# A change to a kernel

A Trainium2 kernel in Tile. Each change is traced through the code before it is run; then its result is given, and at the end why.

## The inputs

From the reference program:

~~~python
D_MODEL = 1024
BATCH = 1
SEQ = 256
DEPTH = 2
GRID_W = 64
CTX_LEN = 256
HEAD_DIM = 64
N_HEADS = D_MODEL // 128
N_KV_HEADS = N_HEADS // 4
GQA_GROUP = N_HEADS // N_KV_HEADS
ATTN_WIDTH = N_HEADS * HEAD_DIM
KV_WIDTH = N_KV_HEADS * HEAD_DIM
WINDOW = 128
BLOCK = 128
ROPE_THETA = 10000.0
HYENA_ORDER = 2
HYENA_WIDTH = D_MODEL // 4
SHORT_CONV = 3
FILTER_BANDS = 16
FILTER_EMB = 2 * FILTER_BANDS + 1
FILTER_HIDDEN = 64
DECAY_TARGET = 1e-2
FAST_DECAY_PCT = 0.3
SLOW_DECAY_PCT = 1.5
FNET_WIDTH = D_MODEL // 4
FNET_GROUPS = 4
FNET_GROUP_DIM = FNET_WIDTH // FNET_GROUPS
N_BRANCHES = 3
Q_END = ATTN_WIDTH
K_END = Q_END + KV_WIDTH
V_END = K_END + KV_WIDTH
HY_END = V_END + (HYENA_ORDER + 1) * HYENA_WIDTH
FN_END = HY_END + FNET_WIDTH
IN_WIDTH = FN_END + N_BRANCHES * D_MODEL
D_FF = 256 * ((8 * D_MODEL // 3 + 255) // 256)
N_EXPERTS = 8
TOP_K = 2
EPS = 1e-6
kernel_name = "hybrid_dit_swa_hyena_fnet_moe"
~~~

The reference program's inputs, by name, type and shape:

~~~text
x: float32 [1, 256, 1024]
c: float32 [1, 1024]
ctx: float32 [1, 256, 1024]
c_ctx: float32 [1024]
w_ada: float32 [2, 1024, 6144]
b_ada: float32 [2, 6144]
norm1_g: float32 [2, 1024]
norm2_g: float32 [2, 1024]
w_in: float32 [2, 1024, 4864]
q_norm_g: float32 [2, 64]
k_norm_g: float32 [2, 64]
attn_sink: float32 [2, 8]
hy_conv_w: float32 [2, 3, 1, 768]
hy_conv_b: float32 [2, 768]
hy_filt_w1: float32 [2, 33, 64]
hy_filt_b1: float32 [2, 64]
hy_filt_freq1: float32 [2, 64]
hy_filt_w2: float32 [2, 64, 64]
hy_filt_b2: float32 [2, 64]
hy_filt_freq2: float32 [2, 64]
hy_filt_w3: float32 [2, 64, 1024]
hy_bias: float32 [2, 2, 256]
w_proj_attn: float32 [2, 512, 1024]
w_proj_hyena: float32 [2, 256, 1024]
w_proj_fnet: float32 [2, 256, 1024]
w_out: float32 [2, 1024, 1024]
ffn_w_gate: float32 [1, 1024, 2816]
ffn_w_up: float32 [1, 1024, 2816]
ffn_w_down: float32 [1, 2816, 1024]
moe_router: float32 [1, 1024, 8]
moe_w_gate: float32 [1, 8, 1024, 2816]
moe_w_up: float32 [1, 8, 1024, 2816]
moe_w_down: float32 [1, 8, 2816, 1024]
~~~

## The kernel

This version passes the check below. Parts that the changes do not touch are left out, as marked.

~~~python
import itertools
import math
from contextlib import ExitStack, contextmanager
import numpy as np
import concourse.bass as bass
import concourse.tile as tile
from concourse import mybir
F32 = mybir.dt.float32
F32R = mybir.dt.float32r
BF16 = mybir.dt.bfloat16
I32 = mybir.dt.int32
AF = mybir.ActivationFunctionType
OP = mybir.AluOpType
AX = mybir.AxisListType
D = 1024
# ... lines 16 to 19 left out
E = 8
# ... lines 21 to 39 left out
class Run:
# ... lines 41 to 43 left out
        self.before = None
        self.count = 0
        self.live = 0
        self.last = None
    def item(self, chunks, mms, evac, same=False):
# ... lines 49 to 66 left out
    def load(self, c):
        c["get"] = self.b.chunk(*c["src"])
        self.live += 1
    def ahead(self):
        for ch, _, _ in self.items:
            for c in ch:
                if c["get"] is None:
                    if self.live >= 3:
                        return
                    self.load(c)
    def go(self):
        self.ahead()
        while self.items:
            ch, mms, evac = self.items[0]
            for c in ch:
                if c["get"] is None:
                    self.load(c)
# ... lines 84 to 97 left out
class Builder:
# ... lines 99 to 103 left out
    def pool(self, name, bufs=1, **kw):
# ... lines 105 to 114 left out
        return self.psum.tile([128, 512], F32, name=self.lab + "mm", tag="mm", bufs=3)
    def ax(self):
        return self.psum.tile([128, 512], F32, name=self.lab + "ax", tag="ax", bufs=4)
    def copy(self, out, in_):
        self.nc.scalar.activation(out, in_, AF.Copy)
    def split(self, src, hi, lo):
        nc = self.nc
        return nc.scalar.activation(hi, src, AF.Copy), nc.vector.tensor_tensor(lo, src, hi.bitcast(F32), OP.subtract)
    def halves(self, t, n):
        hi, lo = self.V(F32R), self.V(F32R)
# ... lines 125 to 131 left out
    def ring(self):
        if self.extra:
            self.turn += 1
        raw, hl = (self.stream, 4), (self.stream, 3)
        if self.extra:
            if self.turn % (4 + XRAW) >= 4:
                raw = self.extra, XRAW
            if self.turn % (3 + XHL) >= 3:
                hl = self.extra, XHL
        return raw, hl
    def raw(self):
        return self.stream.tile([128, 1024], F32, name="raw", tag="raw", bufs=4)
    def next(self, src, nk):
        return self.ready.pop(0) if self.ready else self.chunk(src, nk)
    def chunk(self, src, nk, cols=512):
        n = nk * cols
        (rp, nraw), (pool, nhl) = self.ring()
        raw = rp.tile([128, 1024], F32, name="raw", tag="raw", bufs=nraw)
        dma = self.dma = self.nc.sync.dma_start(raw[:, :n], src)
        if self.last_dma is not None:
            self.order(dma, self.last_dma)
        hi = pool.tile([128, 1024], F32R, name="whi", tag="whi", bufs=nhl)
        lo = pool.tile([128, 1024], F32R, name="wlo", tag="wlo", bufs=nhl)
# ... lines 155 to 157 left out
        def get(k, c0, c1):
            s = slice(k * cols + c0, k * cols + c1)
# ... lines 160 to 225 left out
                st["ps"] = self.psum.tile([128, 512], F32, name="ad", tag="ad", bufs=1)
# ... lines 227 to 236 left out
                nc.tensor.matmul(st["ps"][32 * j:32 * j + 32, :], self.cs[:, k, :],
                                 raw[j % 2], start=(k == 0), stop=(k == KD - 1),
                                 tile_position=(0, 32 * j), skip_group_check=True)
# ... lines 240 to 279 left out
        ps = self.ax()
# ... lines 281 to 294 left out
    def prenorm(self, half):
        bc = self.rstd(half)
        for k in range(KD):
            if not half:
                self.xr.append(self.W())
            c = slice(256 * half, 256 * half + 256)
            self.nc.vector.tensor_tensor(self.xr[k][:, c], self.xT[k][:, c], bc[:, :256], OP.mult)
    def modulate(self, l, i, half, k, f):
        nc = self.nc
        hi, lo = self.hslices(half)[k]
        sh = 0 if i == 0 else 24
        A, b = self.A[l][i][:, half, k:k + 1], self.mod[l][:, half, sh + k:sh + k + 1]
        nc.scalar.activation(hi, f, AF.Identity, bias=b, scale=A)
        nc.vector.tensor_scalar(f, f, A, b, OP.mult, OP.add)
        return lo, f, hi.bitcast(F32), OP.subtract
    def norm(self, l, i, halves):
        nc = self.nc
        for half in halves:
            bc = self.rstd(half)
            late = None
            for k in range(KD):
# ... lines 316 to 318 left out
                if late:
                    nc.vector.tensor_tensor(*late)
                late = new
            nc.vector.tensor_tensor(*late)
# ... lines 323 to 327 left out
    def group_K(self, chunks, rhs, cols, evac, pool, ntile=4):
        ps = [pool() for _ in range(ntile)]
        tot = sum(c[1] for c in chunks)
        k0 = 0
        for ci, (src, nk) in enumerate(chunks):
            get = self.next(src, nk)
            last = ci == len(chunks) - 1
            order = [(t, k) for t in range(ntile) for k in range(nk)] if last else \
                [(t, k) for k in range(nk) for t in range(ntile)]
            for t, k in order:
# ... lines 338 to 343 left out
        ps = pool()
# ... lines 345 to 348 left out
    def group_R(self, srcs, rhs, halves, evac):
        w = []
        for ap in srcs:
# ... lines 352 to 357 left out
        for half in range(halves):
            c = slice(256 * half, 256 * half + 256)
            ps = [self.any() for _ in range(4)]
            order = [(t, k) for k in range(n - 1) for t in range(4)] + [(t, n - 1) for t in range(4)]
            for t, k in order:
                s = slice(128 * t, 128 * t + 128)
# ... lines 364 to 369 left out
    def order(self, ins, after):
        if after is not None:
            self.tc.add_manual_dep(ins.ins, after.ins.name, mybir.DependencyInfo(
                mybir.DependencyClass.NoSync, mybir.DependencyReason.DATA), reason="order")
    @contextmanager
    def in_order(self):
# ... lines 376 to 379 left out
        for i in bb.instructions[n:]:
            e = last.get(i.engine)
            if e is not None:
                self.tc.add_manual_dep(i, e.name, mybir.DependencyInfo(
                    mybir.DependencyClass.NoSync, mybir.DependencyReason.DATA), reason="order")
# ... lines 385 to 392 left out
        ps = self.ax()
# ... lines 394 to 431 left out
    def spec_loads(self):
# ... lines 433 to 439 left out
        for l in range(2):
            bias = self.W()
            nc.gpsimd.dma_start(bias, a["hy_bias"][l:l + 1, :].to_broadcast([128, 512]))
            self.spec_in.append((w3, dec, bias))
    def spectrum(self, l, Fm, F2, tabs):
        nc, a = self.nc, self.a
        w3, dec, bias = self.spec_in[l]
        S, Df, acc = [], [], None
        for tt in range(2):
# ... lines 449 to 466 left out
            for op, lst in ((OP.add, S), (OP.subtract, Df)):
# ... lines 468 to 476 left out
        for i, (fc, src, wb) in enumerate(((0, S, 1), (128, S, 1), (-1, Df, 0), (384, Df, 0), (-2, S, 1))):
# ... lines 478 to 482 left out
            if wb:
                nc.gpsimd.tensor_tensor(tabs[i], tabs[i], bias, OP.add)
# ... lines 485 to 504 left out
        for tt in range(2):
# ... lines 506 to 513 left out
    def long_conv(self, z, tabs, o, S, Fm):
# ... lines 515 to 528 left out
        def times(p, ps):
# ... lines 530 to 532 left out
            for q, a, b, op in ((0, ta, tbm, OP.subtract), (1, tbm, td, OP.add)):
# ... lines 534 to 554 left out
        out, ps, ts = [], [], []
# ... lines 556 to 571 left out
        for ps in pz:
# ... lines 573 to 581 left out
        for ps in pg:
# ... lines 583 to 605 left out
    def fnet(self, u, S, CB, CL, out):
        hi, lo = [[self.V(F32R) for _ in range(2)] for _ in range(2)]
        last = None
        for i in range(S):
# ... lines 610 to 635 left out
            def last(ps=ps, d=slice(256 * i, 256 * i + 256)):
# ... lines 637 to 658 left out
    def head_norm(self, q):
# ... lines 660 to 662 left out
        ss = self.small.tile([128, 8], F32, name="ss", tag="ss", bufs=4)
        nc.vector.reduce_sum(ss, sq.rearrange("p (h d) -> p h d", d=HD), axis=AX.X)
        nc.vector.tensor_scalar(ss, ss, 1.0 / HD, EPS, OP.mult, OP.add)
        r = self.rsqrt(ss, 8)
# ... lines 667 to 713 left out
        of = self.W()
# ... lines 715 to 740 left out
    def attend(self, l, j, g, hp, kts, QT, KT, VV, oT):
# ... lines 742 to 765 left out
        for h in range(2):
            p = self.W()
            ex = nc.scalar.activation(p[:, :n], sc[h][:, :n], AF.Exp, bias=ng[:, h:h + 1],
                                      accum_out=sm[:, h:h + 1])
            self.order(ex, self.last_sig)
            P.append(p)
        self.last_exp = nc.scalar.activation(es, es, AF.Exp)
        self.order(self.last_exp, self.last_sig)
# ... lines 774 to 777 left out
        for h in range(2):
# ... lines 779 to 782 left out
            nc.vector.scalar_tensor_tensor(lo[:, :n], f, r, hi[:, :n].bitcast(F32), OP.mult, OP.subtract)
# ... lines 784 to 810 left out
        r = slice(64 * g, 64 * g + 64)
        d = slice(128 * j, 128 * j + 128)
        self.split(po[r, :256].rearrange("p (i t) -> p i t", i=2), oT[0][r, 2 * hp:2 * hp + 2, d], oT[1][r, 2 * hp:2 * hp + 2, d])
        yield
    def mixers(self, l):
# ... lines 816 to 873 left out
        def kv(j0):
            def ev(ps):
                p3 = ps.rearrange("p (j c) -> p j c", j=2)
                d = slice(128 * j0, 128 * j0 + 256)
# ... lines 878 to 890 left out
        raw = []
# ... lines 892 to 896 left out
        def gate(t, b):
            def ev(ps):
# ... lines 899 to 903 left out
                else:
                    self.last_sig = nc.scalar.activation(g, ps[:, :n], AF.Sigmoid)
                    self.order(self.last_sig, self.last_exp)
            tile(a["w_inT"][l, 4 + 3 * t + b], ev)
        def sigmoids():
            for g in raw:
                self.last_sig = nc.scalar.activation(g, g, AF.Sigmoid)
                self.order(self.last_sig, self.last_exp)
# ... lines 912 to 962 left out
        run.before = launch
# ... lines 964 to 975 left out
        run.before = None
# ... lines 977 to 982 left out
        for x in range(3):
            run.keep((a["w_out0"][l, x], 2))
# ... lines 985 to 989 left out
        for t in range(KD):
            c = slice(256 * (t % 4), 256 * (t % 4) + 256)
# ... lines 992 to 995 left out
    def out0(self, m):
# ... lines 997 to 1007 left out
        def evo0(d, ps):
            for s in range(2):
                evo(d, ps[:, 256 * s:256 * s + 256], slice(256 * s, 256 * s + 256), s)
        self.group_K([(a["w_out0"][0, x], 2) for x in range(4)], lambda k: m[k], 512, evo0, self.any)
        self.group_R([a["w_out1"][k] for k in range(KD)], lambda k, c: (m[k][0][:, c], m[k][1][:, c]), 2,
                     lambda t, ps, c, half: evo(4 + t, ps, c, half))
    def ffn(self):
# ... lines 1015 to 1018 left out
        for f0, f1 in ((0, 6), (6, 11)):
            act = []
            spare = [b[:, 512 * i:512 * i + 512] for b in (self.big(F32R), self.big(F32R)) for i in range(4)]
            for fg in range(f0, f1):
                sil = {}
                def ev(t, ps, c, half=0):
                    w = c.stop - c.start
                    if t < 2:
                        if half == 0:
                            sil[t] = self.W()
                            act.append(tuple(spare.pop() if spare else self.W(F32R) for _ in range(2)))
                        nc.scalar.activation(sil[t][:, c], ps[:, :w], AF.Silu)
                    else:
                        s, o = sil[t - 2], act[2 * (fg - f0) + t - 2]
                        nc.vector.tensor_tensor(s[:, c], s[:, c], ps[:, :w], OP.mult)
                        self.split(s[:, c], o[0][:, c], o[1][:, c])
                if fg == 0:
                    self.group_R([a["ffn_gu0"][k] for k in range(KD)], lambda k, c: (hh[k][:, c], hl[k][:, c]), 2, ev)
                else:
                    for t in range(4):
                        self.tile_T(a["ffn_gu"][4 * (fg - 1) + t], rhs, 512, lambda ps: ev(t, ps, slice(0, 512)), self.any)
                        self.fill(1)
            nk = 2 * (f1 - f0)
            def evd(d, ps, c, half):
                nc.vector.scalar_tensor_tensor(self.xT[d][:, c], ps[:, :256], self.mod[0][:, half, 40 + d:41 + d],
                                               self.xT[d][:, c], OP.mult, OP.add)
                if f1 == 11:
                    self.sumsq_add(d, c)
            def evd2(d, ps):
                for s in range(2):
                    evd(d, ps[:, 256 * s:256 * s + 256], slice(256 * s, 256 * s + 256), s)
            for gi in range(2):
                if f1 == 11 and gi == 1:
                    self.group_R([a["ffn_d"][gi, :, 2 * f0 + k, :] for k in range(nk)],
                                 lambda k, c: (act[k][0][:, c], act[k][1][:, c]), 2,
                                 lambda t, ps, c, half: evd(4 * gi + t, ps, c, half))
                else:
                    ch = [(a["ffn_d"][gi, :, 2 * f0 + k:2 * f0 + k + 2, :], 2) for k in range(0, nk, 2)]
                    self.group_K(ch, lambda k: act[k], 512, lambda t, ps: evd2(4 * gi + t, ps), self.any)
                self.fill(2)
        self.fill(99)
    def router_consts(self):
        nc, a = self.nc, self.a
        A, sh = self.A[1][1][:, 0, :], self.mod[1][:, 0, 24:32]
        sm = self.moe1
        wr = self.wr
        self.wa = sm.tile([128, KD, E], F32, name="wa")
        nc.vector.tensor_tensor(self.wa, wr, A[:, :, None].to_broadcast([128, KD, E]), OP.mult)
        self.lg0 = sm.tile([128, E], F32, name="lg0")
        self.arow = self.tmp.tile([128, D], F32, name="arow")
        ps = self.ax()
        for k in range(KD):
            nc.tensor.matmul(ps[:, :E], sh[:, k:k + 1].to_broadcast([128, 128]), wr[:, k, :], start=(k == 0), stop=(k == KD - 1))
        self.copy(self.lg0, ps[:, :E])
        for q in range(2):
            ps = self.ax()
            for k in range(4):
                nc.tensor.transpose(ps[:, 128 * k:128 * k + 128], A[:, 4 * q + k:4 * q + k + 1].to_broadcast([128, 128]),
                                    self.ident)
            self.copy(self.arow[:, 512 * q:512 * q + 512], ps)
    def out1(self, m):
        nc, a = self.nc, self.a
        sm = self.moe1
        ss = sm.tile([128, 3, 2], F32, name="ss2")
        xa = [self.tmp.tile([128, D], F32, name=f"xa{tt}") for tt in range(2)]
        self.hr = [[sm.tile([128, D], F32R, name=f"hr{tt}{y}") for y in range(2)] for tt in range(2)]
        lgp = []
        todo = []
        rows = {}
        def flush():
            while todo:
                d = todo.pop(0)
                if d == 0:
                    lgp.extend([self.psum.tile([128, 512], F32, name="ad", tag="ad", bufs=1), self.ax()])
                q, t = divmod(d, 4)
                for tt in range(2):
                    if t == 0:
                        rows[q, tt] = self.any()
                    nc.tensor.transpose(rows[q, tt][:, 128 * t:128 * t + 128], self.xT[d][:, 128 * tt:128 * tt + 128], self.ident)
                for tt in range(2):
                    nc.tensor.matmul(lgp[tt][:, :E], self.xT[d][:, 128 * tt:128 * tt + 128], self.wa[:, d, :],
                                     start=(d == 0), stop=(d == KD - 1))
                for i, tq, c in ((0, (0, 3), slice(0, 512)), (1, (1, 2), slice(0, 384)), (2, (1, 3), slice(384, 512))):
                    if (q, t) == tq:
                        for tt in range(2):
                            nc.scalar.activation(self.hr[tt][0][:, c], rows[q, tt][:, c], AF.Square, accum_out=ss[:, i, tt:tt + 1])
# ... lines 1105 to 1122 stand in the diff
                gets.append(self.next(srcs[len(gets)], 2))
# ... lines 1124 to 1130 stand in the diff
                for k, t in order:
                    self.mm3(ps[t][:, :256], get(k, t * 128, t * 128 + 128), m[2 * x + k],
                             start=(x == 0 and k == 0), stop=(x == 3 and k == 1))
                    if x == 3 and k == 1:
                        flush()
                        d = 4 * q + t
                        nc.vector.scalar_tensor_tensor(self.xT[d][:, :256], ps[t][:, :256], self.mod[1][:, 0, 16 + d:17 + d],
                                                       self.xT[d][:, :256], OP.mult, OP.add)
                        todo.append(d)
                if x == 0:
                    flush()
                if (q, x) == (0, 1):
                    self.router_consts()
        flush()
        self.ready = gets[8:]
        y = self.rsqrt(v, 2)
        lg = sm.tile([128, 2, E], F32, name="lg")
        for tt in range(2):
# ... lines 1149 to 1154 stand in the diff
        nc.vector.tensor_tensor(m0, a1, a0, OP.is_gt)
        nc.vector.tensor_tensor(m1, a1, a0, OP.is_equal)
        nc.vector.tensor_tensor(m1, m1, self.low8[:, None].to_broadcast([128, 2, E, E]), OP.mult)
        nc.vector.tensor_tensor(m0, m0, m1, OP.add)
        rk = sm.tile([128, 2, E], F32, name="rk")
        nc.vector.reduce_sum(rk, m0, axis=AX.X)
        sel = sm.tile([128, 2, E], BF16, name="sel")
        nc.vector.tensor_scalar(sel, rk, 2.0, None, OP.is_lt)
        pp = self.ax()
        self.cnt = sm.tile([128, 2], F32, name="cnt")
        nc.tensor.matmul(pp[:, 0:8], self.ltrib, sel[:, 0, :], start=True, stop=True)
        nc.tensor.matmul(pp[:, 8:16], self.onesb, sel[:, 0, :], start=True, stop=False)
        nc.tensor.matmul(pp[:, 8:16], self.ltrib, sel[:, 1, :], start=False, stop=True)
# ... lines 1168 to 1190 stand in the diff
        return self.nc.vector.tensor_tensor(self.P[:, :, e0:e0 + 2, :], self.iota[:, None, None, :].to_broadcast([128, 2, 2, 128]),
                                            self.posm[:, :, e0:e0 + 2, None].to_broadcast([128, 2, 2, 128]), OP.is_equal)
    def weigh(self):
        nc, sm = self.nc, self.moe1
        self.comb = sm.tile([128, 2, 2, E], F32R, name="comb")
        f = sm.tile([128, 3, 2, E], F32, name="f01")
        v = sm.tile([128, 6, 2], F32, name="v01")
        for i in range(2):
            nc.vector.tensor_scalar(f[:, i], self.rk, float(i), None, OP.is_equal)
# ... lines 1200 to 1206 stand in the diff
        for i in range(2):
            nc.vector.tensor_tensor(f[:, i], f[:, i], v[:, 5 - i, :, None].to_broadcast([128, 2, E]), OP.mult)
        nc.vector.tensor_tensor(f[:, 2], f[:, 0], f[:, 1], OP.add)
        self.split(f[:, 2], self.comb[:, 0], self.comb[:, 1])
        self.cnti = sm.tile([128, 1], I32, name="cnti")
        nc.vector.tensor_copy(self.cnti, self.cnt[:, 0:1])
    def slots(self, P, ne, then=None):
        nc = self.nc
        xe = [[], []]
        n = 128 * ne
        pss = []
        for d in range(KD):
            if d % 3 == 0:
                pss = [self.ax() for _ in range(min(3, KD - d))]
                for y in range(2):
                    for i, ps in enumerate(pss):
                        for tt in range(2):
                            c = 128 * (d + i)
                            nc.tensor.matmul(ps[:, :n], self.hr[tt][y][:, c:c + 128], P[tt],
                                             start=(tt == 0 and y == 0), stop=(tt == 1 and y == 1))
# ... lines 1227 to 1234 stand in the diff
                then(d)
        return xe
    def scatter_side(self, P, comb):
        nc = self.nc
        PT = self.moe.tile([128, 256], F32R, name="PT", tag="PT", bufs=2)
        w = self.moe.tile([128, 1], F32, name="wsl", tag="wsl", bufs=2)
        ps = self.ax()
        for tt in range(2):
            nc.tensor.matmul(ps[:, 128 * tt:128 * tt + 128], P[tt], self.identr, start=True, stop=True)
        for tt in range(2):
            for y in range(2):
                nc.tensor.matmul(ps[:, 256:258], P[tt], comb(y, tt), start=(tt == 0 and y == 0), stop=(tt == 1 and y == 1))
        self.copy(PT, ps[:, 0:256])
        nc.vector.tensor_copy(w, ps[:, 256:257])
        return PT, w
    def expert(self, gu, dn, xe, off, PT, w, then=None):
        nc = self.nc
        aT = self.moe.tile([128, NFK, 2, 128], F32R, name="aT", tag="aT", bufs=1)
        for fg in range(NFG):
            ps = self.mm()
            for x in range(4):
                get = self.next(gu(fg, x), 2)
                for k in range(2):
                    kk = 2 * x + k
                    s = slice(off, off + 128)
                    self.mm3(ps, (xe[0][kk][:, s], xe[1][kk][:, s]), get(k, 0, 512), start=(kk == 0), stop=(kk == 7))
            t = self.moe.tile([128, 256], F32, name="act", tag="act", bufs=2)
            nc.scalar.activation(t, ps[:, 0:256], AF.Silu)
            nc.vector.tensor_tensor(t, t, ps[:, 256:512], OP.mult)
            pt = self.ax()
            for i in range(2):
                nc.tensor.transpose(pt[:, 128 * i:128 * i + 128], t[:, 128 * i:128 * i + 128], self.ident)
            p3 = pt[:, 0:256].rearrange("p (i c) -> p i c", i=2)
            self.split(p3, aT[:, 2 * fg:2 * fg + 2, 0, :], aT[:, 2 * fg:2 * fg + 2, 1, :])
        for gi in range(2):
            if gi and then:
                then()
            ps = self.mm()
            for k in range(0, NFK, 2):
                get = self.chunk(dn(gi, k), 2)
                for q in range(2):
                    kk = k + q
                    self.mm3(ps, (aT[:, kk, 0, :], aT[:, kk, 1, :]), get(q, 0, 512), start=(kk == 0), stop=(kk == NFK - 1))
            hi = self.moe.tile([128, 512], F32R, name="ye", tag="ye", bufs=4)
            lo = self.moe.tile([128, 512], F32R, name="yel", tag="ye", bufs=4)
            nc.scalar.activation(hi, ps, AF.Copy, scale=w)
            nc.vector.scalar_tensor_tensor(lo, ps, w, hi.bitcast(F32), OP.mult, OP.subtract)
            for q in range(4):
                d = 4 * gi + q
                po = self.ax()
                for y, t in enumerate((hi, lo)):
                    nc.tensor.matmul(po[:, :256], t[:, 128 * q:128 * q + 128], PT,
                                     start=(y == 0), stop=(y == 1))
                nc.vector.scalar_tensor_tensor(self.xT[d][:, 0:256], po[:, 0:256], self.mod[1][:, 0, 40 + d:41 + d],
                                               self.xT[d][:, 0:256], OP.mult, OP.add)
# ... lines 1290 to 1296 stand in the diff
                xe = self.xe
                self.weigh()
            for e in (e0, e0 + 1):
                def then():
                    xe[:] = gather(e + 1)
                PT, w = self.scatter_side([self.P[:, tt, e, :] for tt in range(2)],
                                          lambda y, tt: self.comb[:, y, tt, e:e + 1].to_broadcast([128, 2]))
                self.expert(lambda fg, x: a["moe_gu"][e, fg, x], lambda gi, k: a["moe_d"][e, gi, :, k:k + 2, :],
                            xe, 128 * (e - e0), PT, w, then if e % 2 and e + 1 < E else None)
    def overflow(self):
        nc, a, tc = self.nc, self.a, self.tc
        n = nc.values_load(self.cnti[0:1, 0:1], min_val=0, max_val=256)
        with tc.If(n > CAP):
            with tc.For_i(0, E, 1) as e:
                pe = self.moe.tile([128, 2], F32, name="pe", tag="pe", bufs=1)
                ce = self.moe.tile([128, 2, 2, 2], F32R, name="ce", tag="ce", bufs=1)
                P = []
                for tt in range(2):
                    nc.vector.tensor_copy(pe[:, tt:tt + 1], self.posm[:, tt, bass.ds(e, 1)])
                    for y in range(2):
                        nc.vector.tensor_copy(ce[:, y, tt, :], self.comb[:, y, tt, bass.ds(e, 1)].bitcast(F32).to_broadcast([128, 2]))
                    p = self.moe.tile([128, 128], F32R, name="Pe", tag="Pe", bufs=2)
                    nc.vector.tensor_scalar(p, self.iota, float(CAP), pe[:, tt:tt + 1], OP.add, OP.is_equal)
                    P.append(p)
                xe = self.slots(P, 1)
                PT, w = self.scatter_side(P, lambda y, tt: ce[:, y, tt, :])
                self.expert(lambda fg, x: a["moe_gu"][bass.ds(e, 1), fg, x].rearrange("o p k c -> p (o k c)"),
                            lambda gi, k: a["moe_d"][bass.ds(e, 1), gi, :, k:k + 2, :].rearrange("o p k c -> p (o k c)"),
                            xe, 0, PT, w)
    def dump(self, units, n):
        nc = self.nc
        for i, (hi, lo) in enumerate(units):
            t = self.W()
            nc.vector.tensor_tensor(t[:, :n], hi[:, :n].bitcast(F32), lo[:, :n].bitcast(F32), OP.add)
            nc.sync.dma_start(self.a["dbg"][:, i, :n], t[:, :n])
    def run(self):
        nc, a, tc = self.nc, self.a, self.tc
        with self.es:
            self.cp = self.pool("cp")
            self.small = self.pool("small", bufs=2)
            self.psum = self.pool("psum", space=bass.MemoryType.PSUM)
            self.stream = self.pool("stream")
            self.turn, self.extra = -1, None
            self.filler = []
            self.ready = []
            self.last_dma = None
            self.nv = 0
            self.main()
    def main(self):
        nc, a, tc = self.nc, self.a, self.tc
        sbuf = lambda name, bufs=1, **kw: tc.tile_pool(name=name, bufs=bufs, **kw)
        self.flip = False
        self.xp = self.pool("xp")
        dram = self.pool("dram", space=bass.MemoryType.DRAM)
        self.tabd = [dram.tile([128, 512], F32, name=f"tabd{i}") for i in range(5)]
        with sbuf("work", NW) as self.work:
            self.bigp = self.work
            self.constants()
            self.load_x()
            self.filter_mlp()
            for k in range(KD):
                sq = self.acc if k == 0 else self.W()
                nc.scalar.activation(sq, self.xT[k], AF.Square)
                if k:
                    nc.vector.tensor_tensor(self.acc, self.acc, sq, OP.add)
            self.new_h(512)
            self.xr = []
            self.prenorm(0)
            self.prenorm(1)
            self.spec_loads()
            steps = self.ada_steps(0, 0, True)
            for s in steps[:2]:
                s()
            self.fm0 = self.load_split("Fm", 1024, nc.sync, True)
            F2 = self.load_split("F2", 512, nc.sync)
            fm = lambda tt, c: self.fm0(512 * tt + c, 512 * tt + c + 128)
            self.tabs = [[self.W(name="tab") for _ in range(5)], self.tabd]
            tab1 = [self.W(name="tab") for _ in range(5)]
            spec0 = self.spectrum(0, fm, F2, self.tabs[0])
            self.rest = self.spectrum(1, fm, F2, tab1)
            for s in steps[2:]:
                s()
                next(spec0, None)
            late = None
            for k in range(KD):
                for half in range(2):
                    new = self.modulate(0, 0, half, k, self.xr[k][:, 256 * half:256 * half + 256])
                    if late:
                        nc.vector.tensor_tensor(*late)
                    late = new
            nc.vector.tensor_tensor(*late)
            self.constants2()
            if self.stop == "h":
                return self.dump(list(zip(*self.h)), 512)
            self.filler = self.ada_steps(0, 1) + self.ada_steps(0, 2)
            self.out0(self.mixers(0))
            self.new_h(512)
            self.norm(0, 1, (0,))
            self.norm(0, 1, (1,))
            for g in range(3):
                self.filler += self.ada_steps(1, g)
            self.ffn()
            if self.stop == "x1":
                for k in range(8):
                    nc.sync.dma_start(a["dbg"][:, k, :], self.xT[k])
                return
        self.nv = NV1
        with sbuf("bigp", side="right") as self.bigp:
            with sbuf("work1", NW1, side="right") as self.work:
                self.new_h(512)
                self.norm(1, 0, (0,))
                self.norm(1, 0, (1,))
                m = self.mixers(1)
            self.moe1 = self.pool("moe1")
            self.extra = self.pool("extra")
            with sbuf("tmp", side="right") as self.tmp, self.in_order():
                self.out1(m)
        with sbuf("moe") as self.moe:
            self.experts()
            self.overflow()
            for d in range(KD):
                nc.sync.dma_start(a["out"][:, d, :], self.xT[d][:, 0:256])
def _tables():
    f = np.float32
    cst = np.zeros((128, 512), f)
    cst[:, 0:128] = np.eye(128)
# ... lines 1423 to 1490 left out
def host(inp):
# ... lines 1492 to 1509 left out
    for l in range(2):
        s = slice(64 * l, 64 * l + 64)
# ... lines 1512 to 1529 left out
    o["w_out0"] = _tile(inp["w_out"], 2).reshape(4, 4, 128, 2, 512)[[0, 2, 3]]
# ... lines 1531 to 1543 left out
    o["moe_gu"] = _tile(gu(inp["moe_w_gate"][0], inp["moe_w_up"][0]), 2)
# ... lines 1545 to 1558 left out
~~~

## The check

Each version is built for the chip and then run in the instruction-level simulator with its race detector on. The run must end, and the outputs must be finite and agree with the reference within bounds. A version can fail by a data race, a semaphore race, a deadlock, NaN or inf, wrong values, a read of memory that it has not written, or a refusal by the build. The simulator fills memory that was never written with NaN and refuses most reads of bytes that still belong to an earlier tile. Tile gives a tile its slot at its first write; tiles of one tag take their slots in the order in which the code first writes them, while other ready work may be reordered; a deadlock over slots is found when the kernel is built.

## Change 1, to the kernel above

~~~diff
--- before.py
+++ after.py
@@ -1105,18 +1105,17 @@
                 if t == 3:
                     c = slice(512 * q, 512 * q + 512)
                     if q:
+                        nc.vector.tensor_tensor(ss01, ss[:, 0, :], ss[:, 1, :], OP.add)
                         nc.vector.tensor_tensor(v[:, :2], ss01, ss[:, 2, :], OP.add)
                         first.append(nc.vector.tensor_scalar(v[:, :2], v[:, :2], 1.0 / D, EPS, OP.mult, OP.add))
                     for tt in range(2):
                         ins = nc.vector.tensor_tensor(xa[tt][:, c], rows[q, tt], self.arow[:, c], OP.mult)
                         if q:
                             self.order(ins, first[0])
-                if (q, t) == (1, 2):
-                    nc.vector.tensor_tensor(ss01, ss[:, 0, :], ss[:, 1, :], OP.add)
         ss01 = ss[:, 0, :]
         v = self.small.tile([128, 8], F32, name="var", tag="var", bufs=2)
         first = []
-        srcs = [a["w_out0"][1 + q, x] for q in range(2) for x in range(4)] + [a["moe_gu"][0, 0, x] for x in range(2)]
+        srcs = [a["w_out0"][1 + q, x] for q in range(2) for x in range(4)] + [a["moe_gu"][0, 0, x] for x in range(4)]
         gets = []
         def load(n):
             while len(gets) < min(n, len(srcs)):
@@ -1124,7 +1123,7 @@
         for q in range(2):
             ps = [self.any() for _ in range(4)]
             for x in range(4):
-                load(4 * q + x + 3)
+                load(4 * q + x + 5)
                 get = gets[4 * q + x]
                 order = [(k, t) for k in range(2) for t in range(4)] if x < 3 else \
                     [(k, t) for t in range(4) for k in range(2)]
@@ -1149,6 +1148,11 @@
             nc.vector.scalar_tensor_tensor(lg[:, tt, :], lgp[tt][:, :E], y[:, tt:tt + 1], self.lg0, OP.mult, OP.add)
         for tt in range(2):
             nc.scalar.activation(self.hr[tt][0], xa[tt], AF.Copy, scale=y[:, tt:tt + 1])
+        for tt in range(2):
+            nc.gpsimd.tensor_scalar(xa[tt][:, 512:], xa[tt][:, 512:], y[:, tt:tt + 1], None, OP.mult)
+        for tt in range(2):
+            hi, lo = self.hr[tt]
+            nc.gpsimd.tensor_tensor(lo[:, 512:], xa[tt][:, 512:], hi[:, 512:].bitcast(F32), OP.subtract)
         m0, m1 = (self.tmp.tile([128, 2, E, E], F32, name=f"rk{i}") for i in range(2))
         a1 = lg[:, :, None, :].to_broadcast([128, 2, E, E])
         a0 = lg[:, :, :, None].to_broadcast([128, 2, E, E])
@@ -1168,23 +1172,18 @@
         nc.tensor.matmul(pp[:, 16:24], self.onesb, sel[:, 0, :], start=True, stop=False)
         nc.tensor.matmul(pp[:, 16:24], self.onesb, sel[:, 1, :], start=False, stop=True)
         self.posm = sm.tile([128, 2, E], F32, name="posm")
-        late = nc.vector.tensor_scalar(self.posm, sel, -1e4, 1e4, OP.mult, OP.add)
-        def low(q):
-            c = slice(512 * q, 512 * q + 512)
-            for tt in range(2):
-                hi, lo = self.hr[tt]
-                ins = nc.vector.scalar_tensor_tensor(lo[:, c], xa[tt][:, c], y[:, tt:tt + 1], hi[:, c].bitcast(F32),
-                                                     OP.mult, OP.subtract)
-                self.order(ins, late)
+        nc.vector.tensor_scalar(self.posm, sel, -1e4, 1e4, OP.mult, OP.add)
         nc.vector.tensor_tensor(self.posm, self.posm, pp[:, 0:16].rearrange("p (t e) -> p t e", t=2), OP.add)
         self.P = sm.tile([128, 2, E, 128], F32R, name="P")
-        late = self.places(0)
-        low(0)
-        low(1)
+        self.places(0)
+        for tt in range(2):
+            hi, lo = self.hr[tt]
+            nc.vector.scalar_tensor_tensor(lo[:, :512], xa[tt][:, :512], y[:, tt:tt + 1], hi[:, :512].bitcast(F32),
+                                           OP.mult, OP.subtract)
         nc.vector.reduce_max(self.cnt[:, 0:1], pp[:, 16:24], axis=AX.X)
         self.lg, self.rk = lg, rk
         def more(d):
-            if d in (2, 5, 7):
+            if d == 5:
                 self.ready.append(self.chunk(a["moe_gu"][0, (len(self.ready)) // 4, len(self.ready) % 4], 2))
         self.xe = self.slots([self.P[:, tt, 0:2, :] for tt in range(2)], 2, more)
     def places(self, e0):
@@ -1200,7 +1199,7 @@
             nc.vector.tensor_tensor(f[:, 2], self.lg, f[:, i], OP.mult)
             nc.vector.reduce_sum(v[:, i, :], f[:, 2], axis=AX.X)
         nc.vector.tensor_tensor(v[:, 2, :], v[:, 1, :], v[:, 0, :], OP.subtract)
-        nc.scalar.activation(v[:, 3, :], v[:, 2, :], AF.Exp)
+        self.order(nc.scalar.activation(v[:, 3, :], v[:, 2, :], AF.Exp), self.tail[0])
         nc.vector.tensor_scalar(v[:, 4, :], v[:, 3, :], 1.0, None, OP.add)
         nc.vector.reciprocal(v[:, 5, :], v[:, 4, :])
         nc.vector.tensor_tensor(v[:, 4, :], v[:, 3, :], v[:, 5, :], OP.mult)
@@ -1227,8 +1226,8 @@
             ps = pss[d % 3]
             hi, lo = (self.moe1.tile([128, 256], F32R, name="xe", tag="xe", bufs=16) for _ in range(2))
             sh = self.mod[1][:, 0, 24 + d:25 + d]
-            nc.scalar.activation(hi[:, :n], ps[:, :n], AF.Identity, bias=sh)
-            self.tail = nc.vector.scalar_tensor_tensor(lo[:, :n], ps[:, :n], sh, hi[:, :n].bitcast(F32), OP.add, OP.subtract)
+            up = nc.scalar.activation(hi[:, :n], ps[:, :n], AF.Identity, bias=sh)
+            self.tail = up, nc.vector.scalar_tensor_tensor(lo[:, :n], ps[:, :n], sh, hi[:, :n].bitcast(F32), OP.add, OP.subtract)
             xe[0].append(hi)
             xe[1].append(lo)
             if then:
@@ -1290,7 +1289,7 @@
     def experts(self):
         a = self.a
         def gather(e):
-            self.order(self.places(e), self.tail)
+            self.order(self.places(e), self.tail[1])
             return self.slots([self.P[:, tt, e:e + 2, :] for tt in range(2)], 2)
         for e0 in range(0, E, 2):
             if e0 == 0:
~~~

### Trace

1. The diff in order.
 - Flush: the `ss01` add moves from (1,2) to (1,3), on tile `ss`.
 - `srcs` grows from 10 to 12 chunks, and `load(4 * q + x + 3)` becomes `+ 5`. This touches tags `raw`, `whi` and `wlo` in `stream` and `extra`.
 - Two GpSimd passes produce columns 512 to 1023 of `xa` and of `hr[tt][1]`.
 - `low(q)` and its `order` calls go; a vector loop covers columns 0 to 511.
 - `more` loads only at d == 5.
 - `self.tail` becomes a pair. Exp in `weigh` is ordered after `tail[0]`, and `gather` uses `tail[1]`.

2. `ss01`. Could the sum miss a term? `ss[:, 1]` is written by the Square at (1,2) and `ss[:, 2]` by the Square at (1,3). Both stand in the code before the moved add, and t rises from 2 to 3. The sum is 0 + 1 + 2 as before. `ss01` is bound before the first call of `flush`. Closed.

3. Indices of the chunks. After the loop `gets[8:]` holds four chunks, gu[0,0,0..3]. At d == 5 `len(self.ready)` is 4, which gives `[0, 1, 0]`, the fifth. The expert takes fg 0, x 0..3, then fg 1, x 0. The sequence matches.

4. GpSimd half. `hi` is Copy of `xa` times y over all 1024 columns, and it stands before the in-place `xa[:, 512:] *= y`, so Tile holds the write behind that read. Then `lo` is scaled `xa` minus `hi` on the right half, and the vector loop reads only the unscaled left half. All operands are in SBUF, so the rule that GpSimd has no PSUM access is kept. `y` is written by `rsqrt` earlier. Each Pool core reads only the partitions it wrote. Every column of `lo` is written before `slots` reads it. The values agree.

5. `tail`. `up` is the ACT instruction and the second member the vector one. Exp is on ACT, and `places` returns a vector instruction. `weigh` runs after `slots` has set the pair. The types and engines fit.

6. Prefetch depth: which slots do the first loads take? The mixers end with `for x in range(3): run.keep((a["w_out0"][l, x], 2))`, and `out1` takes its first sources through `self.next`, which pops `self.ready`. For l = 1 these are w_out0[1, 0..2], exactly `srcs[0..2]`. They were loaded while `self.extra` was None, so they sit in `stream`, where `whi` and `wlo` have 3 slots. All three are filled.

7. `self.turn` starts at -1 and rises only when `extra` is set. The first new chunk, number 3, has turn 0. `turn % (3 + XHL) >= 3` is false for turns 0, 1 and 2 whatever XHL is. So chunks 3, 4 and 5 take `stream` slots and must wait for the readers of chunks 0, 1 and 2 in turn. Only chunk 6 (turn 3) can go to `extra`.

8. Trips by hand, q = 0.
 - Old, x = 0: load(3), nothing new. x = 1: load(4), chunk 3 waits for the x = 0 matmuls, already ahead on PE.
 - New, x = 0: load(5), chunks 3 and 4. Their conversions wait for the matmuls of x = 0 and x = 1.
 - New, x = 1: load(6), chunk 5. Its conversion waits for the matmuls of x = 2. Then come the x = 1 matmuls, then `router_consts` since (q, x) == (0, 1).
 - x = 2: load(7), chunk 6, then the x = 2 matmuls.
 The conversion lines 155 to 157 are left out; `split` writes hi on ACT and lo on VectorE, and chunk's `hi`/`lo` tiles fit that.

9. Does a wait on a later matmul close a cycle? `out1` runs within `self.in_order()`, which adds an edge from each instruction to the previous one of its engine, so nothing may overtake. ACT order is: conversion of 3, 4, 5, then the copies in `router_consts`. PE order is: x = 0, x = 1, the router matmuls and transposes, then x = 2. ACT stands at conversion 5 until PE finishes x = 2. Can PE pass the router part with no ACT copy done?

10. `router_consts` takes `self.ax()` three times: logits, arow half 0, arow half 1. Each is drained only by `self.copy`, which is an ACT instruction behind conversion 5. Tag `ax` has 4 banks. The four accumulators `ps = [self.any() for _ in range(4)]` are live throughout q = 0.

11. How many of those four are `ax`? The body of `any` is left out; `self.flip = False` in `main` suggests alternation between `mm` (3) and `ax` (4). The later budget can be counted: in q = 1, four accumulators, two `rows` and one `lgp` ax tile make 7 banks. Alternation gives mm 2 + 1 = 3 and ax 2 + 1 + 1 = 4, an exact fit. So two `ax` banks are held by the accumulators.

12. Then the router's first `ax` takes the third bank and the second takes the fourth. The third `ax` needs the first one released, hence its ACT copy to `lg0`. That copy is behind conversion 5, conversion 5 needs a slot freed by the x = 2 matmuls, and those are behind the transposes into the third `ax`. The cycle is closed: ACT conversion 5, PE x = 2, PE transposes, ACT copy, ACT conversion 5. Accumulators cannot be released sooner, since their evacuation is at x == 3.

13. Was that cycle open before? With `+ 3`, the x = 1 trip converted only chunk 3, whose slot needs x = 0, ahead of the router on PE. The ACT copies then ran and the third `ax` got its bank. The old distance equals the three kept chunks, so no conversion waited on a later matmul.

14. Weighing. The arithmetic, the indices, the GpSimd half and the tail pair hold. The prefetch of five reuses `stream` slots whose readers come after the router, and the forced engine order makes it a cycle over slots on every schedule, found when the kernel is built. The one soft point is the unseen body of `any`; the bank count supports the alternation. The forecast is a deadlock.

Verdict before the run: it deadlocks (chance of passing: 17 in 100).

### Result

The version deadlocked.

~~~text
DeadlockException: Deadlock detected!
Tile whi_10494 (needed by I-10496, InstActivation from kernel.py::122) is waiting for a slot of tag 'whi' (without tag= or offset=, a tile's tag is its name) of pool 'stream' (bufs=3); all of that tag's slots are held by whi_10412, whi_10458, whi_10464.
Tile ax_10542 (needed by I-10543, InstMatmult from kernel.py::1076) is waiting for a slot of tag 'ax' (without tag= or offset=, a tile's tag is its name) of pool 'psum' (bufs=4); all of that tag's slots are held by ax_10453, ax_10455, ax_10526, ax_10536.
Tile raw_11063 (needed by I-11064, InstDMACopy from kernel.py::150) is waiting for a slot of tag 'raw' (without tag= or offset=, a tile's tag is its name) of pool 'stream' (bufs=4); all of that tag's slots are held by raw_10492, raw_10548, raw_11039, raw_11051.
Tile raw_11096 (needed by I-11097, InstDMACopy from kernel.py::150) is waiting for a slot of tag 'raw' (without tag= or offset=, a tile's tag is its name) of pool 'extra' (bufs=10); all of that tag's slots are held by raw_10578, raw_10632, raw_10670, raw_10700, raw_10730, raw_10880, raw_10982, raw_10994, raw_11006, raw_11027.
If the tiles on a line above must be live at the same time, raise bufs= for their tag or give some of them another tag.
  line 1553, in kernel: with tile.TileContext(nc, schedule_with_timeline_sim=True) as tc:
~~~

## Trying a fix

Step 12's cycle: `whi_10494`, the sixth chunk, waits behind `whi_10412`, the third; `ax_10542`, the router's third bank, waits on `ax_10526`. The router must follow the x = 2 matmuls on PE; moving its call keeps the prefetch of five.

~~~diff
--- before.py
+++ after.py
@@ -1139,5 +1139,5 @@
                 if x == 0:
                     flush()
-                if (q, x) == (0, 1):
+                if (q, x) == (0, 2):
                     self.router_consts()
         flush()
~~~

PE now reaches the x = 2 matmuls without the router, so conversion 5 gets its slots and the three router copies follow. `wa` and `arow` are still written before the first flush that uses them. Conversion 6, turn 3, goes to `extra`. The risk is the unseen XHL: it must be at least 2, or conversion 7 waits for the x = 3 matmuls and holds up the evacuation that `flush` needs. Ten raw slots in `extra` make a larger value likely. Chance of passing: 85 in 100.

The patched version passed the check.

The run confirms that the new order breaks the cycle and that no second fault shows in the simulator; the patched version was not run on a chip. It does not show the value of XHL, whose definition is left out; by the forecast's argument the pass means only that it is at least 2. "The router must follow" is too strong: holding chunk 5's load until after the router call would also break the cycle. The patch cures the fault for the check and keeps the whole change, but gives up any overlap of the router's copies with the x = 2 matmuls.

## Why change 1 failed

The rule comes from `in_order` and the slots together: an instruction that waits for a slot holds up everything behind it on its engine. So no conversion may wait for a matmul that stands behind work needing a later instruction of the converting engine. Before the change, `load(4 * q + x + 3)` held three chunks, the one in use included, which is the depth of `whi` and `wlo` in `stream`, so each conversion up to the router call waited only for matmuls already ahead of the router on PE.

On a chip. The build stops while the instructions are being ordered, so no program exists and nothing reaches a chip.

The trace in hindsight. The forecast was right. Steps 6 to 12 decided it, and the message confirms their `whi` and `ax` waits. Step 7's "Only chunk 6 (turn 3) can go to `extra`" holds for `whi` and `wlo` among chunks 3 to 6; `raw` switches at `turn % (4 + XRAW) >= 4`, so chunk 6's `raw` stays in `stream`. Step 11 rested on the left-out body of `any`; two of the four `ax` holders are numbered well before the other two, which supports two accumulators there. Step 8 rested on left-out lines for the conversion; the message names `InstActivation` from line 122, the line of `split`, as waiting, which fits it. Step 14's "The one soft point is the unseen body of `any`" therefore left out a second one. The patched version keeps the GpSimd half, the `tail` pair and the prefetch of five, and passed with them, as steps 4 and 5 expected of the first two.

To carry over. When a prefetch is deepened under forced per-engine order, list which pool each new chunk's slot comes from, counting from the rotation's start value, and check that no conversion waits for a matmul queued behind work that itself needs a later instruction of the converting engine.
